# A change to a kernel

A Trainium2 kernel in Tile. Each change is traced through the code before it is run; then its result is given, and at the end why.

## The inputs

From the reference program:

~~~python
D_MODEL = 2048
BATCH = 1
SEQ = 512
DEPTH = 1
GMLP_CHUNK = 128
GMLP_GROUPS = 4
GMLP_GROUP_DIM = 128
GMLP_WIDTH = GMLP_GROUPS * GMLP_GROUP_DIM
DN_HEADS = 8
DN_HEAD_DIM = 128
DN_WIDTH = DN_HEADS * DN_HEAD_DIM
DN_CONV = 4
DN_CHUNK = 64
XA_HEADS = 4
XA_HEAD_DIM = 128
XA_WIDTH = XA_HEADS * XA_HEAD_DIM
N_MEM = 256
MIX_WIDTH = GMLP_WIDTH + DN_WIDTH + XA_WIDTH
EPS = 1e-6
SEG_WIDTHS = (GMLP_WIDTH, GMLP_WIDTH, GMLP_WIDTH,
              DN_WIDTH, DN_WIDTH, DN_WIDTH, DN_WIDTH, DN_HEADS, DN_HEADS,
              XA_WIDTH, XA_WIDTH)
IN_WIDTH = sum(SEG_WIDTHS)
SPLIT_POINTS = tuple(sum(SEG_WIDTHS[:i + 1]) for i in range(len(SEG_WIDTHS) - 1))
CHUNK = 64
Q_BLOCK = 128
HEAD_DIM = 128
D_MIX = D_MODEL
D_SB = D_MIX // 2
D_CH = D_MIX - D_SB
N_HEADS_SB = D_SB // HEAD_DIM
N_HEADS_CH = D_CH // HEAD_DIM
LEFT_CHUNKS = 8
BAND = LEFT_CHUNKS + 1
REL_CLIP = 256
N_REL = REL_CLIP + CHUNK
D_IN = 4 * D_SB + 4 * D_CH
NORM_EPS = 1e-6
NEG_BIG = -1e30
def setup_inputs(seed=0):
    out = dict(first_inputs(seed))
    for name, value in second_inputs(seed + 1).items():
        if name != "x":
            out[name + "_2"] = value
    return out
def setup_inputs(seed=0):
    import zlib
    import numpy as np
    out = dict(_drawn_inputs(seed))
    spreads = {}
    factors = {'gmlp_ln_g': 4.169,
     'gmlp_ln_b': 3.996,
     'gmlp_bs': 3.055,
     'mem_norm_g': 8.0,
     'norm_g_2': 6.546,
     'q_norm_g_2': 8.0,
     'k_norm_g_2': 8.0,
     'rel_bias_2': 8.0}
    for name, (base, spread) in spreads.items():
        noise = np.random.default_rng([zlib.crc32(name.encode()), seed]).standard_normal(out[name].shape)
        drawn = base * np.exp(spread * noise) if base else spread * noise
        out[name] = __import__('jax').numpy.asarray(drawn.astype(out[name].dtype))
    for name, factor in factors.items():
        out[name] = (out[name] * factor).astype(out[name].dtype)
    return out
~~~

## The kernel

This version passes the check below. Parts that the changes do not touch are left out, as marked.

~~~python
import math
import numpy as np
import concourse.bass as bass
import concourse.tile as tile
from concourse import mybir
F32 = mybir.dt.float32
F32R = mybir.dt.float32r
AF = mybir.ActivationFunctionType
ALU = mybir.AluOpType
AX = mybir.AxisListType
P = 128
S = 512
D = 2048
KT = D // P
TB = S // P
M = 256
MB = M // P
EPS = 1e-6
HD = 128
SCALE = HD ** -0.5
C_GU, C_GV, C_GZ, C_DQ, C_DK, C_DV, C_DZ = 0, 512, 1024, 1536, 2560, 3584, 4608
C_AB, C_CQ, C_CZ = 5632, 5648, 6160
NB = 2
# ... lines 24 to 31 left out
B_SQ, B_SK, B_SV, B_SG, B_CQ, B_CK, B_CV, B_CG = (1024 * _i for _i in range(8))
class Ctx:
    pass
class Task:
    def __init__(self, gen, ready):
        self.gen, self.ready, self.done = gen, ready, False
class Flow:
    def __init__(self):
        self.t, self.tasks, self.at = 0.0, [], {}
    def spawn(self, gen, delay=0.0):
        t = Task(gen, self.t + delay)
        self.tasks.append(t)
        return t
    def _step(self, task):
        try:
            pe, delay = next(task.gen)
            self.t += pe
            task.ready = self.t + delay
        except StopIteration:
            task.done = True
            self.tasks.remove(task)
    def main(self, ns):
        self.t += ns
        for task in list(self.tasks):
            if task.ready <= self.t:
                self._step(task)
    def join(self, *tasks):
        while not all(t.done for t in tasks):
            ready = [t for t in self.tasks if t.ready <= self.t]
            if ready:
                for t in ready:
                    self._step(t)
            else:
                self.t = min(t.ready for t in self.tasks)
    def mark(self, key, delay):
        self.at[key] = self.t + delay
    def after(self, *keys):
        while not all(k in self.at and self.t >= self.at[k] for k in keys):
            yield 0.0, 200.0
def split(nc, hi, lo, src, scale=None, lo_engine=None):
    e = lo_engine or nc.vector
    if scale is None:
        nc.scalar.copy(hi, src)
        e.tensor_tensor(lo, src, hi.bitcast(F32), op=ALU.subtract)
    else:
        nc.scalar.activation(hi, src, AF.Copy, scale=scale)
        e.scalar_tensor_tensor(lo, src, scale, hi.bitcast(F32), op0=ALU.mult, op1=ALU.subtract)
class Weights:
    def __init__(self, nc, raw, hl, ahead):
        self.nc, self.raw, self.hl, self.ahead = nc, raw, hl, ahead
        self.src, self.done, self.made, self.count = [], {}, 0, 0
    def add(self, ap):
        self.src.append(ap)
    def prep(self, upto):
        nc = self.nc
        while self.made < min(upto, len(self.src)):
            i = self.made
            r = self.raw.tile([P, 1024], F32, name=f"wr{i}", tag="wr")
            nc.sync.dma_start(r, self.src[i])
            hi = self.hl.tile([P, 1024], F32R, name=f"wh{i}", tag="wh")
            lo = self.hl.tile([P, 1024], F32R, name=f"wl{i}", tag="wl")
            nc.scalar.copy(hi, r)
            e = nc.gpsimd if i > 16 and i % 2 else nc.vector
            e.tensor_tensor(lo, r, hi.bitcast(F32), op=ALU.subtract)
            self.done[i] = (hi, lo)
            self.made += 1
    def next(self):
        i = self.count
        self.count += 1
        self.prep(i + 1 + self.ahead)
        return self.done.pop(i)
def emit(tc, I, O, dbg=None):
    nc = tc.nc
    from contextlib import ExitStack
    with ExitStack() as st:
        c = Ctx()
        c.nc, c.tc, c.dbg, c.flow = nc, tc, dbg or {}, Flow()
        c.const = st.enter_context(tc.tile_pool(name="const", bufs=1))
        c.act = st.enter_context(tc.tile_pool(name="act", bufs=1))
        raw = st.enter_context(tc.tile_pool(name="wraw", bufs=3))
        hl = st.enter_context(tc.tile_pool(name="whl", bufs=4))
        c.ps = st.enter_context(tc.tile_pool(name="ps", bufs=2, space=bass.MemoryType.PSUM))
        c.dram = st.enter_context(tc.tile_pool(name="dram", bufs=2, space=bass.MemoryType.DRAM))
# ... lines 115 to 118 left out
        c.Ah = [c.act.tile([P, S], F32R, name=f"Ah{k}") for k in range(KT)]
        c.Al = [c.act.tile([P, S], F32R, name=f"Al{k}") for k in range(KT)]
        c.Mt = c.act.tile([P, KT, S], F32, name="Mt")
# ... lines 122 to 126 left out
def dump(c, name, ap, idx=None):
    if name in c.dbg:
        dst = c.dbg[name] if idx is None else c.dbg[name][idx]
        c.nc.scalar.dma_start(dst, ap)
def pool(c, name, bufs):
    return c.tc.tile_pool(name=name, bufs=bufs, reuse_waits="tile")
def ptile(c, tag, name):
    return c.ps.tile([P, 512], F32, name=name, tag=tag)
def constants(c, I):
    nc, p = c.nc, c.const
    c.cols = p.tile([P, 4, KT], F32, name="cols")
    nc.scalar.dma_start(c.cols, I["gcols"])
    c.ident = p.tile([P, P], F32, name="ident")
    nc.gpsimd.dma_start(c.ident, I["consts"][:, 0])
    c.ones = p.tile([P, 1], F32, name="ones")
    nc.gpsimd.memset(c.ones, 1.0)
    c.neg_half = p.tile([P, 16], F32, name="neg_half")
    nc.gpsimd.memset(c.neg_half, -0.5)
    c.row = p.tile([P, S], F32, name="row")
    c.rx = p.tile([P, TB], F32, name="rx")
    c.rI = p.tile([P, P], F32R, name="rI")
    nc.gpsimd.tensor_copy(c.rI, c.ident)
def chunk_constants(c, I, p):
    nc = c.nc
    c.c1 = p
    c.mi = p.tile([P, 64], F32, name="mi")
    nc.scalar.dma_start(c.mi, I["consts"][:, 5, 0:64])
    c.rM1 = p.tile([P, P], F32R, name="rM1")
    c.fold = p.tile([P, 16], F32, name="fold")
    nc.scalar.dma_start(c.fold, I["consts"][:, 9, 0:16])
def rsqrt_small(c, out, in_, eps):
    nc = c.nc
    n = 1
    for d in in_.shape[1:]:
        n *= d
    nc.vector.tensor_scalar(out, in_, eps, None, op0=ALU.add)
    h = c.neg_half[:, :n]
    if len(out.shape) == 3:
        h = h.rearrange("p (a b) -> p a b", a=out.shape[1])
    nc.gpsimd.tensor_tensor(out, out, h, op=ALU.pow)
def split_col(c, p, name, col, n):
    nc = c.nc
    t = p.tile([P, 2, n], F32R, name=name, tag="colsplit", bufs=2)
    nc.vector.tensor_copy(t[:, 0], col)
    nc.vector.tensor_tensor(t[:, 1], col, t[:, 0].bitcast(F32), op=ALU.subtract)
    return t
def row_of(c, out, t, n):
    nc = c.nc
    for b in range(n):
        for i in range(2):
            nc.tensor.matmul(out[:, b * P:(b + 1) * P], lhsT=t[:, i, b:b + 1].to_broadcast([P, P]), rhs=c.rI,
                             start=(i == 0), stop=(i == 1))
def mm3(nc, out, lhs, rhs, start, stop, **kw):
    nc.tensor.matmul(out, lhsT=lhs[0], rhs=rhs[0], start=start, stop=False, **kw)
    nc.tensor.matmul(out, lhsT=lhs[0], rhs=rhs[1], start=False, stop=False, **kw)
    nc.tensor.matmul(out, lhsT=lhs[1], rhs=rhs[0], start=False, stop=stop, **kw)
def cut(pair, sl):
    return pair[0][:, sl], pair[1][:, sl]
def split_tiles(c, p, tag, name, src, n=S, scale=None, bufs=None):
    hi = p.tile([P, n], F32R, name=name + "h", tag=tag + "h", bufs=bufs)
    lo = p.tile([P, n], F32R, name=name + "l", tag=tag + "l", bufs=bufs)
    if len(src.shape) == 3:
        split(c.nc, *(t.rearrange("p (b t) -> p b t", b=src.shape[1]) for t in (hi, lo)), src, scale=scale)
    else:
        split(c.nc, hi, lo, src, scale=scale)
    return hi, lo
def feature(c, rhs_h=None, rhs_l=None, n=S, q=None, after=None):
    rhs_h, rhs_l = rhs_h or c.Ah, rhs_l or c.Al
    q = ptile(c, "m", f"f{c.w.count}") if q is None else q
    for half in range(2):
        wh, wl = c.w.next()
        for kk in range(8):
            k = half * 8 + kk
            mm3(c.nc, q, cut((wh, wl), slice(kk * 128, kk * 128 + 128)), (rhs_h[k], rhs_l[k]), k == 0, k == KT - 1)
            if after:
                after(k)
            c.flow.main(3 * n / 2.4 + 10)
    return q
TAGS = [["x", "x", "m", "m"], ["sc", "sc", "o", "o"]]
# ... lines 206 to 208 left out
    def run(ws, j0):
        for b in range(blocks):
            for n, w in enumerate(ws):
                for kk in range(2):
                    k = 2 * (j0 + n) + kk
                    mm3(c.nc, q[b], cut((lhs_h[k], lhs_l[k]), slice(b * P, b * P + P)),
                        cut(w, slice(kk * 512, kk * 512 + 512)), k == 0, k == KT - 1)
                    c.flow.main(650)
            if each and j0 + len(ws) == 8:
                each(b, q[b])
# ... lines 219 to 227 left out
def first_block(c, I):
    nc, tc, flow = c.nc, c.tc, c.flow
    c.kd = c.dram.tile([P, 4, M], F32, name="kmem", tag="kmem", bufs=1)
    c.vd = c.dram.tile([P, MB, 512], F32, name="vmem", tag="vmem", bufs=1)
    with pool(c, "c1", 1) as c1:
        chunk_constants(c, I, c1)
        with pool(c, "mem", 1) as p:
            memory(c, I, p)
        delta(c, I)
    c.nga = 2
    with pool(c, "gm", 2) as p:
        gates(c, I, p)
# ... lines 240 to 262 left out
def memory(c, I, p):
    nc, flow = c.nc, c.flow
    mh = [p.tile([P, M], F32R, name=f"mh{k}") for k in range(KT)]
    ml = [p.tile([P, M], F32R, name=f"ml{k}") for k in range(KT)]
# ... lines 267 to 275 left out
    acc = p.tile([P, S], F32, name="macc")
    rs = p.tile([P, MB], F32, name="mrs")
    row = p.tile([P, M], F32, name="mrow_s")
    def stats():
        for g in range(8):
            t = p.tile([P, S], F32, name=f"msq{g}", tag="sq", bufs=4)
            nc.scalar.activation(t, c.M[8 + g], AF.Square, scale=D ** -0.5)
            nc.gpsimd.tensor_copy(acc, t) if g == 0 else nc.gpsimd.tensor_tensor(acc, acc, t, op=ALU.add)
            yield 0, 800
        nc.gpsimd.tensor_tensor(acc[:, 0:M], acc[:, 0:M], acc[:, M:], op=ALU.add)
        yield 0, 10000
        q = ptile(c, "x", "mss")
        for b in range(MB):
            nc.tensor.matmul(q[:, b:b + 1], lhsT=acc[:, b * P:(b + 1) * P], rhs=c.ones, start=True, stop=True)
        rsqrt_small(c, rs, q[:, 0:MB], EPS)
        t = split_col(c, p, "mcs", rs, MB)
# ... lines 292 to 306 left out
    def each(b, q):
        if b == 0:
            flow.join(st)
            for i in range(4):
                t = p.tile([P, M], F32, name=f"mk{i}", tag="mk", bufs=2)
                nc.vector.tensor_tensor(t, qs[i], row, op=ALU.mult)
                nc.sync.dma_start(c.kd[:, i], t)
                dump(c, "mk", t, i)
        t = p.tile([P, 512], F32, name=f"mv{b}", tag="mv", bufs=2)
        nc.vector.tensor_scalar(t, q, rs[:, b:b + 1], None, op0=ALU.mult)
        nc.sync.dma_start(c.vd[:, b], t)
# ... lines 318 to 320 left out
def token_norm(c, I, p):
    nc, flow = c.nc, c.flow
    acc = p.tile([P, S], F32, name="xacc")
    for k in range(KT):
# ... lines 325 to 328 left out
        t = p.tile([P, S], F32, name=f"xsq{k}", tag="sq", bufs=4)
        nc.scalar.activation(t, c.M[k], AF.Square, scale=D ** -0.5)
        nc.gpsimd.tensor_copy(acc, t) if k == 0 else nc.gpsimd.tensor_tensor(acc, acc, t, op=ALU.add)
    flow.mark("x", 0)
    yield 0, 5000
    q = ptile(c, "x", "xss")
    for b in range(TB):
        nc.tensor.matmul(q[:, b:b + 1], lhsT=acc[:, b * P:(b + 1) * P], rhs=c.ones, start=True, stop=True)
    rsqrt_small(c, c.rx, q[:, 0:TB], EPS)
    t = split_col(c, p, "xcs", c.rx, TB)
# ... lines 339 to 343 left out
def decay_weights(c, I, p):
    nc = c.nc
    w = p.tile([P, KT, 32], F32, name="abw")
    nc.gpsimd.memset(w, 0.0)
    nc.scalar.dma_start(w[:, :, 0:16], I["w_ab"])
    nc.gpsimd.tensor_tensor(w[:, :, 0:16], w[:, :, 0:16], c.cols[:, 1].unsqueeze(2).to_broadcast([P, KT, 16]), op=ALU.mult)
    return w
def decay_projection(c, w, norm):
    nc = c.nc
    q = ptile(c, "m", "ab")
    for i in range(4):
        for g in range(4):
            k = 4 * i + g
            nc.tensor.matmul(q[g * 32:g * 32 + 32], lhsT=w[:, k], rhs=c.M[k], start=(i == 0), stop=(i == 3), tile_position=(0, g * 32))
        c.flow.main(900)
    c.flow.join(norm)
    c.ab = c.M[0]
    nc.vector.tensor_tensor(c.ab, q, c.row, op=ALU.mult)
NT = 3
def decay(c, I):
    nc = c.nc
    q = ptile(c, "x", "abT")
    for b in range(TB):
        nc.tensor.matmul(q[:, b * 16:(b + 1) * 16], lhsT=c.ab[:, b * P:(b + 1) * P], rhs=c.fold, start=True, stop=True)
    q3 = q[:, 0:TB * 16].rearrange("p (b f) -> p b f", b=TB)
    n = [P, TB, 8]
    small = c.M[1][:, 0:8 * TB * 8].rearrange("p (a b f) -> p a b f", a=8, b=TB)
    cc = c.Mt[:, 2:4].rearrange("p a (b i) -> p (a b) i", b=4)[:, 0:5]
    nc.sync.dma_start(cc[:, 0:4], I["consts"][:, 1:5])
    nc.sync.dma_start(cc[:, 4], I["consts"][:, 8])
    nc.gpsimd.tensor_copy(c.rM1, cc[:, 1])
    a, e, u, d, ru, l, g = (small[:, i] for i in range(7))
    rows = small[:, 7, 0:2]
    nc.sync.dma_start(rows, I["ab_rows"].partition_broadcast(P))
    nc.vector.tensor_tensor(a, q3[:, :, 0:8], rows[:, 0:1].to_broadcast(n), op=ALU.add)
    c.beta = c.c1.tile(n, F32, name="beta")
    nc.scalar.activation(c.beta, q3[:, :, 8:16], AF.Sigmoid)
    nc.scalar.activation(e, a, AF.Abs)
    nc.scalar.activation(e, e, AF.Exp, scale=-1.0)
    nc.vector.tensor_scalar(u, e, 1.0, None, op0=ALU.add)
    nc.vector.tensor_scalar(d, u, -1.0, None, op0=ALU.add)
# ... lines 385 to 390 left out
    al = small[:, 7, 2:3]
    nc.scalar.activation(al, rows[:, 1:2], AF.Exp)
    nc.vector.scalar_tensor_tensor(g, l, -1.0, al.to_broadcast(n), op0=ALU.mult, op1=ALU.mult)
    dump(c, "g", g)
    dump(c, "beta", c.beta)
    c.gh = c.c1.tile(n, F32R, name="gh")
    c.gl = c.c1.tile(n, F32R, name="gl")
    nc.vector.tensor_copy(c.gh, g)
    nc.vector.tensor_tensor(c.gl, g, c.gh.bitcast(F32), op=ALU.subtract)
    c.convw = c.c1.tile([P, 24, 4], F32, name="convw")
    nc.sync.dma_start(c.convw, I["convw"])
    c.dng = c.c1.tile([P, 1], F32, name="dng")
# ... lines 403 to 406 left out
    for i in range(5):
        nc.tensor.matmul(q4[:, i], lhsT=cc[:, i], rhs=g, start=True, stop=True)
    c.eg = c.c1.tile([P, 5, TB, 8], F32, name="eg")
    nc.scalar.activation(c.eg, q4, AF.Exp)
    c.flow.mark("decay", 0)
    yield 450, 0
def delta_decays(c, s):
# ... lines 414 to 418 left out
    for j in range(NB):
        h = s.hb + j
        Gh = p.tile(n4, F32R, name=f"Gh{h}", tag="Gh", bufs=1)
        Gl = p.tile(n4, F32R, name=f"Gl{h}", tag="Gl", bufs=1)
        nc.gpsimd.tensor_tensor(Gh, mi, c.gh.bitcast(F32)[:, :, h:h + 1].to_broadcast(n4), op=ALU.mult)
        nc.gpsimd.tensor_tensor(Gl, mi, c.gl.bitcast(F32)[:, :, h:h + 1].to_broadcast(n4), op=ALU.mult)
        yield 0, 5000
        q = ptile(c, "x", f"df{h}")
        q4 = q[:, 0:256].rearrange("p (b i) -> p b i", b=TB)
        nc.tensor.matmul(q4, lhsT=c.rM1, rhs=Gh, start=True, stop=False)
        nc.tensor.matmul(q4, lhsT=c.rM1, rhs=Gl, start=False, stop=True)
        e = p.tile(n4, F32, name=f"E{h}", tag="E", bufs=3)
        nc.scalar.activation(e, q4, AF.Exp)
        nc.gpsimd.tensor_tensor(e, e, mi, op=ALU.mult)
        s.E.append(e)
        yield 250, 1500
    c.flow.mark(("E", s.hb), 1000)
def chunks(t):
    return t.rearrange("p (b a i) -> p b a i", b=TB, a=2)
def conv(c, p, t, y, out):
    nc = c.nc
    q = scaled_feature(c, p)
    nc.scalar.activation(y, q, AF.Copy, scale=c.convw[:, t, 3:4])
    for s in (1, 2, 3):
        nc.vector.scalar_tensor_tensor(y[:, s:], q[:, :S - s], c.convw[:, t, 3 - s:4 - s], y[:, s:],
                                       op0=ALU.mult, op1=ALU.add)
    nc.scalar.activation(out, chunks(y) if len(out.shape) == 4 else y, AF.Silu)
def delta_features(c, s, tasks):
    nc, p, flow, hb = c.nc, s.p, c.flow, s.hb
    s.KQ = []
    s.AI = p.tile([P, 2, NB, TB, 64], F32, name=f"AI{hb}", tag="AI")
    s.sc = p.tile([P, 7, NB, TB], F32, name=f"sc{hb}", tag="scal")
    for j in range(NB):
        kq = p.tile([P, TB, 4, 64], F32, name=f"kq{hb + j}", tag="kq", bufs=2 * NB)
# ... lines 453 to 464 left out
    for j in range(NB):
        h = hb + j
        v = p.tile([P, S], F32, name=f"v{h}", tag="t", bufs=NT)
# ... lines 468 to 473 left out
def delta_keys(c, s):
# ... lines 475 to 478 left out
    for j in range(NB):
# ... lines 480 to 485 left out
        junk = p.tile([P, P], F32, name=f"jk{h}", tag="r")
        for b in range(TB):
            nc.scalar.activation(junk, q[:, b * P:(b + 1) * P], AF.Square, accum_out=ss[:, b:b + 1])
        nc.vector.tensor_scalar(ss, ss, EPS, None, op0=ALU.add)
        nc.gpsimd.tensor_tensor(rk, ss, c.neg_half[:, 0:TB], op=ALU.pow)
        bt = c.beta[:, :, h]
        nc.vector.tensor_tensor(kds, rk, c.eg[:, 1, :, h], op=ALU.mult)
# ... lines 493 to 495 left out
        kd = p.tile([P, TB, P], F32, name=f"kd{h}", tag="kd", bufs=2 * NB)
# ... lines 497 to 500 left out
        for m, f in enumerate((sA, rk)):
            nc.gpsimd.tensor_tensor(AI[:, m, j], s.E[j], f.unsqueeze(2).to_broadcast(n4), op=ALU.mult)
        yield 900, 0
        pair_products(c, s, j, 0, "kk")
        yield 500, 0
    NU = NB * TB
    AI3 = AI[:, 0].rearrange("p h t i -> p (h t) i")
    d1 = c.dram.tile([4, NU, 32, 32], F32, name=f"d1_{hb}", tag="d1")
    d2 = c.dram.tile([4, NU, 32, 32], F32, name=f"d2_{hb}", tag="d2")
# ... lines 510 to 512 left out
    A = c.Mt[0:4 * NU, 0:2].rearrange("p a (j i) -> p (a j) i", i=32)
    X = c.Mt[0:4 * NU, 2:4].rearrange("p a (j i) -> p (a j) i", i=32)
    tmp = p.tile([4 * NU, 512], F32, name=f"it{hb}", tag="it", bufs=1)
    nc.sync.dma_start(A, d1.rearrange("a u j i -> (a u) j i"))
    nc.gpsimd.memset(X, 0.0)
    nc.gpsimd.memset(X.rearrange("p a b -> p (a b)")[:, ::33], 1.0)
    DA, DX = (bass.AP(t.tensor, t.offset, [t.ap[0], [16 * 33, 2], [32, 16], [1, 16]]) for t in (A, X))
    for j in range(15):
# ... lines 521 to 524 left out
    U, V = X[:, 0:16, 16:], A[:, 16:, 0:16]
    for m in range(0, 16, 2):
        n = [4 * NU, 2, 16, 16 - m]
        t = tmp[:, 0:32 * (16 - m)].rearrange("p (m i j) -> p m i j", m=2, i=16)
        nc.vector.tensor_tensor(t, X[:, m:m + 2, m:16].unsqueeze(2).to_broadcast(n),
                                A[:, m:16, 16:].rearrange("p j i -> p i j").unsqueeze(1).to_broadcast(n), op=ALU.mult)
        nc.vector.tensor_reduce(V[:, m:m + 2], t, axis=AX.X, op=ALU.add, negate=True)
    for i in range(0, 16, 2):
        n = [4 * NU, 16, 2, i + 2]
# ... lines 534 to 538 left out
    s.TT = p.tile([P, NB, TB, 64], F32, name=f"TT{hb}", tag="TT")
    T3 = s.TT.rearrange("p h t i -> p (h t) i")
    nc.gpsimd.memset(s.TT, 0.0)
    for u, pr, co in quarters:
        nc.sync.dma_start(T3[pr, :, co], d2[u].rearrange("u j i -> j u i"))
    TU = p.tile([P, NU, 32], F32, name=f"TU{hb}", tag="TU", bufs=1)
    nc.vector.transpose(TU, T3[:, :, 0:32])
    yield 0, INV
    W = p.tile([P, NU, 32], F32, name=f"iw{hb}", tag="iw", bufs=1)
    q = ptile(c, "x", f"i1_{hb}")[:, 0:NU * 32].rearrange("p (u i) -> p u i", u=NU)
    halves = [(slice(a * 64, a * 64 + 32), slice(a * 64 + 32, a * 64 + 64)) for a in range(2)]
    for a, (lo, hi) in enumerate(halves):
        for u in range(NU):
            nc.tensor.matmul(q[hi, u], lhsT=AI3[lo, u, 32:64], rhs=TU[lo, u], start=True, stop=True,
                             tile_position=(a * 64, a * 64 + 32))
    for lo, hi in halves:
# ... lines 555 to 557 left out
    for a, (lo, hi) in enumerate(halves):
        for u in range(NU):
            nc.tensor.matmul(q[lo, u], lhsT=W[hi, u], rhs=T3[hi, u, 32:64], start=True, stop=True,
                             tile_position=(a * 64 + 32, a * 64))
    for lo, hi in halves:
# ... lines 563 to 566 left out
def pair_products(c, s, j, m, name):
    nc, kq = c.nc, s.KQ[j]
    q = ptile(c, "x", f"{name}{s.hb + j}")[:, 0:256].rearrange("p (b i) -> p b i", b=TB)
    for b in range(TB):
        for a in range(2):
            nc.tensor.matmul(q[a * 64:a * 64 + 64, b], lhsT=kq[:, b, 3 * a], rhs=kq[:, b, (3 * a, 1 + a)[m]], start=True, stop=True)
    nc.vector.tensor_tensor(s.AI[:, m, j], s.AI[:, m, j], q, op=ALU.mult)
def delta_queries(c, s):
# ... lines 575 to 597 left out
def delta_scan(c, s, before):
# ... lines 599 to 602 left out
    KQ, NV, TT, AI, KD = s.KQ, s.NV, s.TT, s.AI, s.KD
    PO = [ptile(c, "o", f"po{hb + j}") for j in range(NB)]
    ot = [p.tile([P, TB, P], F32, name=f"ot{hb + j}", tag="ot", bufs=NB) for j in range(NB)]
    state = [None] * NB
    for n in range(8):
# ... lines 608 to 610 left out
        for j in range(NB):
# ... lines 612 to 614 left out
            if n:
                nc.tensor.matmul(q[j][:, 0:128], lhsT=KQ[j][:, b, 2 * a:2 * a + 2], rhs=state[j], start=True, stop=True)
                rt = p.tile([P, P], F32, name=f"r{h}_{n}", tag="r")
                nc.vector.scalar_tensor_tensor(rt[pa], q[j][pa, 0:128], c.eg[pa, 0, b, h:h + 1], r[j], op0=ALU.mult, op1=ALU.add)
# ... lines 619 to 621 left out
        for j in range(NB):
            h = hb + j
            nc.tensor.matmul(q[j][pa, 128:256], lhsT=TT[pa, j, b], rhs=r[j], start=True, stop=True)
            t = p.tile([P, P], F32, name=f"vn{h}_{n}", tag="vn")
            nc.vector.tensor_scalar(t[pa], q[j][pa, 128:256], s.sc[pa, 4, j, b:b + 1], None, op0=ALU.mult)
            vn.append(t[pa])
        yield 110 * NB, LAT
        for j in range(NB):
            h = hb + j
            if n < 7:
                nc.tensor.matmul(q[j][:, 256:384], lhsT=KD[j][pa, b], rhs=vn[j], start=True, stop=True)
                t = p.tile([P, P], F32, name=f"s{h}_{n}", tag="s", bufs=2 * NB)
                if n:
# ... lines 635 to 638 left out
        for j in range(NB):
            h = hb + j
            w = PO[j][po, b * P:(b + 1) * P]
            nc.tensor.matmul(w, lhsT=AI[pa, 1, j, b], rhs=vn[j], start=True, stop=True)
            if n:
                nc.scalar.copy(ot[j][po, b], q[j][po, 0:128])
# ... lines 645 to 648 left out
    f = p.tile([P, 2, NB, TB], F32, name=f"of{hb}", tag="of")
    for j in range(NB):
        junk = p.tile([P, P], F32, name=f"oj{hb + j}", tag="r")
# ... lines 652 to 663 left out
        nc.scalar.activation(chunks(c.M[4 + h]), chunks(q)[:, :, ::-1], AF.Copy, scale=c.dng)
        dump(c, "ob", c.M[4 + h], h)
        yield 430, 0
LAT = 2200
INV = 52000
CONV = 11000
CONVQ = 11000
OT = 7000
def gates(c, I, p):
    nc, flow = c.nc, c.flow
    xk = c.Mt[:, 12:14].rearrange("p a (h m) -> p (a h) m", m=M)
    xv = c.Mt[:, 14:16]
    nc.sync.dma_start(xk, c.kd)
    nc.sync.dma_start(xv, c.vd)
    c.km = [p.tile([P, 4, M], F32R, name=f"km{i}", bufs=1) for i in "hl"]
    c.vm = [p.tile([P, MB, 512], F32R, name=f"vm{i}", bufs=1) for i in "hl"]
    split(nc, *c.km, xk)
    split(nc, *c.vm, xv)
    tasks = []
    for h in range(4):
        q = split_tiles(c, p, "xq", f"xq{h}", scaled_feature(c, p, SCALE))
        tasks.append(flow.spawn(cross_attention(c, h, p, q, tasks[-1] if tasks else None), 2500))
    s = gmlp(c, I, p)
    for h in range(4):
        flow.join(tasks[h])
        gate(c, p, 12 + h)
    gate(c, p, 10)
    flow.join(s)
    gate(c, p, 11)
    for k in range(KT):
        split(nc, c.Ah[k], c.Al[k], c.M[k])
        dump(c, "mix", c.M[k], k)
def gate(c, p, k):
    nc = c.nc
    t = scaled_feature(c, p)
    nc.scalar.activation(t, t, AF.Silu)
    nc.vector.tensor_tensor(c.M[k], c.M[k], t, op=ALU.mult)
def cross_attention(c, h, p, qhl, before):
    nc = c.nc
    while before and not before.done:
        yield 0, 300
    pr = p.tile([P, TB, M], F32, name=f"xp{h}", tag="xp", bufs=1)
    st = p.tile([P, 3, TB], F32, name=f"xs{h}", tag="xs")
    km = (c.km[0][:, h], c.km[1][:, h])
    for u in range(2):
        q = ptile(c, "x", f"xs{h}_{u}")
        q3 = q.rearrange("p (b m) -> p b m", b=2)
        for v in range(2):
            mm3(nc, q3[:, v], cut(qhl, slice((2 * u + v) * P, (2 * u + v + 1) * P)), km, True, True)
        nc.vector.tensor_reduce(st[:, 0, 2 * u:2 * u + 2], q3, axis=AX.X, op=ALU.max, negate=True)
        for v in range(2):
            b = 2 * u + v
            nc.scalar.activation(pr[:, b], q3[:, v], AF.Exp, bias=st[:, 0, b:b + 1], accum_out=st[:, 1, b:b + 1])
        yield 650, 0
    nc.vector.reciprocal(st[:, 2], st[:, 1])
    nc.vector.tensor_tensor(pr, pr, st[:, 2].unsqueeze(2).to_broadcast([P, TB, M]), op=ALU.mult)
    yield 0, 6000
    th = []
    for m in range(MB):
        q = ptile(c, "x", f"xt{h}_{m}")
        for b in range(TB):
            nc.tensor.transpose(q[:, b * P:(b + 1) * P], pr[:, b, m * P:(m + 1) * P], c.ident)
        th.append(split_tiles(c, p, "xt", f"xt{h}_{m}", q))
        yield 430, 0
    yield 0, 2000
    y = ptile(c, "x", f"xy{h}")
    for m in range(MB):
        mm3(nc, y, tuple(v[:, m, h * P:(h + 1) * P] for v in c.vm), th[m], m == 0, m == MB - 1)
    nc.vector.tensor_copy(c.M[12 + h], y)
    dump(c, "oc", c.M[12 + h], h)
    yield 1300, 0
def gmlp(c, I, p):
    nc, flow = c.nc, c.flow
    ws = p.tile([P, 4, P], F32, name="gws", bufs=1)
    nc.sync.dma_start(ws, I["gws"])
    for g in range(4):
        nc.gpsimd.affine_select(ws[:, g], ws[:, g], pattern=[[1, P]], compare_op=ALU.is_ge, fill=0.0, base=0, channel_multiplier=-1)
    bs = p.tile([P, 4, P], F32, name="gbs", bufs=1)
    nc.sync.dma_start(bs, I["gbs"].partition_broadcast(P))
    ln = p.tile([P, 2, 512], F32, name="gln", bufs=1)
    nc.sync.dma_start(ln, I["gln"].partition_broadcast(P))
    for g in range(4):
        gate(c, p, g)
    v = p.tile([P, TB, 512], F32, name="gv", bufs=1)
    st = p.tile([P, TB, 6], F32, name="gst", bufs=1)
    mv = p.tile([P, TB, 2], F32, name="gmv", bufs=1)
    rs = p.tile([P, TB], F32, name="grs", bufs=1)
    def each(b, q):
        nc.scalar.activation(v[:, b], q, AF.Gelu_apprx_tanh, scale=c.rx[:, b:b + 1])
        nc.vector.bn_stats(st[:, b], v[:, b])
        nc.vector.bn_aggr(mv[:, b], st[:, b])
        rsqrt_small(c, rs[:, b:b + 1], mv[:, b, 1:2], EPS)
        nc.vector.tensor_scalar(v[:, b], v[:, b], mv[:, b, 0:1], rs[:, b:b + 1], op0=ALU.subtract, op1=ALU.mult)
        nc.gpsimd.tensor_tensor(v[:, b], v[:, b], ln[:, 0], op=ALU.mult)
        nc.gpsimd.tensor_tensor(v[:, b], v[:, b], ln[:, 1], op=ALU.add)
    def mix():
        for g in range(4):
            q = ptile(c, "x", f"gs{g}")
            for b in range(TB):
                nc.tensor.matmul(q[:, b * P:(b + 1) * P], lhsT=v[:, b, g * P:(g + 1) * P], rhs=ws[:, g], start=True, stop=True)
            n = [P, TB, P]
            t = p.tile(n, F32, name=f"gs{g}", tag="gt")
            nc.vector.tensor_tensor(t, q.rearrange("p (b t) -> p b t", b=TB), bs[:, g:g + 1].to_broadcast(n), op=ALU.add)
            nc.gpsimd.tensor_tensor(c.M[g], c.M[g], t.rearrange("p b t -> p (b t)"), op=ALU.mult)
            yield 950, 500
    token_group(c, c.Ah, c.Al, TB, 1, each=each)
    return flow.spawn(mix(), 11000)
def boundary(c, I, p):
    nc, flow = c.nc, c.flow
    g1, g1sq = c.cols[:, 3], p.tile([P, KT], F32, name="g1sq", bufs=1)
    nc.vector.tensor_tensor(g1sq, g1, g1, op=ALU.mult)
    acc = c.acc
    xs = []
    def load():
        if len(xs) < KT:
            xs.append(p.tile([P, S], F32, name=f"bx{len(xs)}", tag="bx"))
            nc.sync.dma_start(xs[-1], I["xT"][:, len(xs) - 1])
    def operand(k):
        if k < KT - 1:
            split(nc, c.Ah[k], c.Al[k], c.M[k], scale=c.cols[:, 2, k:k + 1])
    for k in range(3):
        load()
    for k in range(KT):
        load()
        q = feature(c, after=operand if k == KT - 1 else None)
        x = xs[k]
        nc.vector.tensor_tensor(x, x, q, op=ALU.add)
        nc.vector.tensor_scalar(c.M[k], x, g1[:, k:k + 1], None, op0=ALU.mult)
        if k == KT - 1:
            split(nc, c.Ah[k], c.Al[k], c.M[k], scale=c.cols[:, 2, k:k + 1])
        nc.scalar.activation(x, x, AF.Square, scale=D ** -0.5)
        if k:
            nc.gpsimd.tensor_tensor(acc[:, 0], acc[:, 0], x, op=ALU.add)
            nc.vector.scalar_tensor_tensor(acc[:, 1], x, g1sq[:, k:k + 1], acc[:, 1], op0=ALU.mult, op1=ALU.add)
        else:
            nc.gpsimd.tensor_copy(acc[:, 0], x)
            nc.vector.tensor_scalar(acc[:, 1], x, g1sq[:, k:k + 1], None, op0=ALU.mult)
        nc.sync.dma_start(c.y[k], c.M[k])
    m1, m2, r1, r12 = (c.r[:, i] for i in range(4))
    def rest():
        q = ptile(c, "o", "bss")
        for i in range(2):
            for b in range(TB):
                nc.tensor.matmul(q[:, i * TB + b:i * TB + b + 1], lhsT=acc[:, i, b * P:(b + 1) * P], rhs=c.ones, start=True, stop=True)
        rsqrt_small(c, r1, q[:, 0:TB], EPS)
        nc.vector.tensor_tensor(m2, q[:, TB:2 * TB], r1, op=ALU.mult)
        nc.vector.tensor_tensor(m2, m2, r1, op=ALU.mult)
        rsqrt_small(c, r12, m2, EPS)
        nc.vector.tensor_tensor(r12, r12, r1, op=ALU.mult)
        cols = [split_col(c, c.c2, f"bcs{i}", r, TB) for i, r in enumerate((r1, r12))]
        yield 1700, 7000
        for tag, row, t in zip(("o", "sc"), (c.row1, c.row), cols):
            q = ptile(c, tag, f"brow{tag}")
            row_of(c, q, t, TB)
            nc.vector.tensor_copy(row, q)
        yield 860, 0
    return flow.spawn(rest(), 9000)
def second_block(c, I, O):
    nc, tc, flow = c.nc, c.tc, c.flow
    c.y = c.dram.tile([KT, P, S], F32, name="y", tag="y", bufs=1)
    with pool(c, "c2", 1) as c2:
        c.c2 = c2
        c.r = c2.tile([P, 4, TB], F32, name="br")
        c.acc = c2.tile([P, 2, S], F32, name="bacc")
        c.row1 = c.acc[:, 0]
        with pool(c, "bd", 4) as p:
            rest = boundary(c, I, p)
        c.rest = [rest]
        attention(c, I, rest)
        output(c, O)
def attention(c, I, rest):
    nc, tc, flow = c.nc, c.tc, c.flow
    with pool(c, "b2", 2) as p:
        cc = p.tile([P, 4, P], F32, name="cc2", tag="gt")[:, 0:2]
        nc.sync.dma_start(cc, I["consts"][:, 6:8])
        c.rneg = p.tile([P, 3, P], F32R, name="rneg", bufs=1)
        nc.vector.tensor_copy(c.rneg[:, 0:2], cc[:, 0:2])
        nc.vector.tensor_scalar(c.rneg[:, 2], cc[:, 0], 1e30, None, op0=ALU.mult)
        gqk = p.tile([P, 3], F32, name="gqk", bufs=1)
        nc.sync.dma_start(gqk[:, 0:2], I["gqk"])
        nc.vector.scalar_tensor_tensor(gqk[:, 2:3], gqk[:, 0:1], SCALE, gqk[:, 1:2], op0=ALU.mult, op1=ALU.mult)
        c.gqk = gqk[:, 2:3]
        c.qkv = [c.dram.tile([4, P, TB, 512], F32, name=f"qkv{i}", tag=f"qkv{i}", bufs=1) for i in range(3)]
        tasks = []
        for h in range(8):
            if h % 4 == 0:
                token_columns(c, p, 2, h // 4)
            if h >= 2:
                flow.join(tasks[h - 2])
            v = load_columns(c, p, 2, h)
            q = split_tiles(c, p, "q", f"sq{h}", scaled_feature(c, p, SCALE))
            k = split_tiles(c, p, "k", f"sk{h}", scaled_feature(c, p))
            tasks.append(flow.spawn(stick_breaking(c, p, h, q, k, split_values(c, p, h, v), tasks[-1] if tasks else rest), 3500))
        for g in (2, 3):
            for i in (1, 0, 2):
                token_columns(c, p, i, g, i < 2)
            for h in range(4 * g, 4 * g + 4):
                tasks.append(flow.spawn(band_attention(c, I, p, h - 8, tasks[-1])))
        for k in range(KT):
            flow.join(tasks[k])
            gate(c, p, k)
        for k in range(KT):
            split(nc, c.Ah[k], c.Al[k], c.M[k])
def output(c, O):
    nc = c.nc
    with pool(c, "fin", 4) as p:
        ys = []
        def load():
            k = len(ys)
            if k < KT:
                ys.append(p.tile([P, S], F32, name=f"fy{k}", tag="fy"))
                nc.sync.dma_start(ys[k], c.y[k])
                nc.gpsimd.tensor_tensor(ys[k], ys[k], c.row1, op=ALU.mult)
        for k in range(3):
            load()
        for k in range(KT):
            load()
            q = feature(c)
            nc.vector.tensor_tensor(ys[k], ys[k], q, op=ALU.add)
            nc.sync.dma_start(O["out"][k * P:(k + 1) * P], ys[k])
def scaled_feature(c, p, scale=None):
    nc = c.nc
    q = feature(c)
    t = p.tile([P, S], F32, name=f"sf{c.w.count}", tag="ga", bufs=c.nga)
    if scale is None:
        nc.vector.tensor_tensor(t, q, c.row, op=ALU.mult)
    else:
        nc.vector.scalar_tensor_tensor(t, q, scale, c.row, op0=ALU.mult, op1=ALU.mult)
    return t
def token_columns(c, p, i, g, norm=False):
    nc = c.nc
    def each(b, q):
        c.flow.join(*c.rest)
        t = p.tile([P, 512], F32, name=f"tc{i}{g}_{b}", tag="ga", bufs=c.nga)
        nc.vector.tensor_scalar(t, q, c.r[:, 3, b:b + 1], None, op0=ALU.mult)
        if norm:
            t3 = t.rearrange("p (h d) -> p h d", h=4)
            sq = p.tile([P, 512], F32, name=f"tq{i}{g}_{b}", tag="gt")
            m = p.tile([P, 2, 4], F32, name=f"tm{i}{g}_{b}", tag="tm")
            nc.scalar.activation(sq, t, AF.Square, scale=HD ** -0.5)
            nc.vector.tensor_reduce(m[:, 0], sq.rearrange("p (h d) -> p h d", h=4), axis=AX.X, op=ALU.add)
            rsqrt_small(c, m[:, 1], m[:, 0], EPS)
            nc.vector.tensor_tensor(t3, t3, m[:, 1].unsqueeze(2).to_broadcast([P, 4, HD]), op=ALU.mult)
        nc.sync.dma_start(c.qkv[i][g, :, b], t)
    token_group(c, c.Ah, c.Al, TB, 0, each=each)
def load_columns(c, p, i, h):
    r = p.tile([P, TB, P], F32, name=f"lc{i}_{h}", tag=f"lc{i}", bufs=1)
    c.nc.sync.dma_start(r, c.qkv[i][h // 4, :, :, h % 4 * P:(h % 4 + 1) * P])
    return r
def split_values(c, p, h, r):
    vh = p.tile([P, TB, P], F32R, name=f"vh{h}", tag="vh")
    vl = p.tile([P, TB, P], F32R, name=f"vl{h}", tag="vl")
    split(c.nc, vh, vl, r)
    return vh, vl
def stick_breaking(c, p, h, q, k, v, before):
    nc = c.nc
    while before and not before.done:
        yield 0, 300
    groups = ((2, 3), (1,), (0,))
    Z, ZG, T, sps, W = {}, {}, {}, {}, {}
    for g, tag, spare in zip(groups, ("sc", "sc", "o"), ("gt", "gt", "wl")):
        n = sum(S - b * P for b in g)
        zg = ZG[g[0]] = ptile(c, tag, f"sz{h}_{g[0]}")[:, :n]
        t = T[g[0]] = p.tile([P, S], F32, name=f"st{h}_{g[0]}", tag=spare)[:, :n]
        o = 0
        for b in g:
            Z[b] = zg[:, o:o + S - b * P]
            mm3(nc, Z[b], cut(k, slice(b * P, b * P + P)), cut(q, slice(b * P, S)), o == 0, False, skip_group_check=True)
            o += S - b * P
        nc.scalar.activation(t, zg, AF.Abs)
        nc.scalar.activation(t, t, AF.Exp, scale=-1.0)
    for g in groups:
        n = sum(S - b * P for b in g)
        t, zg = T[g[0]], ZG[g[0]]
        nc.scalar.activation(t, t, AF.Ln, bias=1.0)
        nc.vector.scalar_tensor_tensor(t, zg, 0.0, t, op0=ALU.max, op1=ALU.add)
        o = 0
        for b in g:
            nc.gpsimd.affine_select(t[:, o:o + P], t[:, o:o + P], pattern=[[1, P]], compare_op=ALU.is_gt, fill=0.0, base=0, channel_multiplier=-1)
            o += S - b * P
        sp = split_tiles(c, p, f"sp{g[0]}", f"sp{h}_{g[0]}", t, n, bufs=1)
        o = 0
        for b in g:
            sps[b] = cut(sp, slice(o, o + S - b * P))
            o += S - b * P
    def weights(g):
        n = sum(S - b * P for b in g)
        for b in g:
            z = Z[b]
            nc.tensor.matmul(z[:, 0:P], lhsT=c.rI, rhs=c.rneg[:, 2], start=False, stop=False, skip_group_check=True)
            for i in range(2):
                nc.tensor.matmul(z, lhsT=c.rneg[:, 0], rhs=sps[b][i], start=False, stop=(b == TB - 1 and i == 1), skip_group_check=True)
            for b2 in range(b + 1, TB):
                o = (b2 - b) * P
                for i in range(2):
                    nc.tensor.matmul(z[:, o:], lhsT=c.rneg[:, 1], rhs=sps[b2][i], start=False, stop=(b2 == TB - 1 and i == 1),
                                     skip_group_check=True)
        w = p.tile([P, S], F32, name=f"sw{h}_{g[0]}", tag="gt")[:, :n]
        nc.scalar.activation(w, ZG[g[0]], AF.Exp)
        w = split_tiles(c, p, "w", f"sw{h}_{g[0]}", w, n)
        o = 0
        for b in g:
            W[b] = cut(w, slice(o, o + S - b * P))
            o += S - b * P
    def product(b):
        mm3(nc, y[:, b * P:], (v[0][:, b], v[1][:, b]), W[b], b == TB - 1, b == 0, skip_group_check=True)
    y = ptile(c, "o", f"sy{h}")
    yield 4900, SB[0]
    weights(groups[0])
    yield 800, SB[1]
    weights(groups[1])
    yield 1500, SB[2]
    product(3)
    product(2)
    weights(groups[2])
    yield 2800, SB[3]
    product(1)
    yield 500, 0
    product(0)
    nc.vector.tensor_copy(c.M[h], y)
    yield 650, 0
BD = (1500, 4000, 2500, 4500)
SB = (8500, 2000, 2000, 4000)
def blocks(t):
    return t.rearrange("p (b t) -> p b t", b=TB)
def band_attention(c, I, p, h, before):
    nc = c.nc
    while not before.done:
        yield 0, 300
    if h % 4 == 0:
        c.band = [load_columns(c, p, i, 8 + h) for i in range(2)]
        yield 0, 4000
    qk = c.band
    bias = p.tile([P, 512], F32, name=f"cb{h}", tag="cb", bufs=1)
    src = I["rel"]
    nc.sync.dma_start(bias, bass.AP(src.tensor, src.offset + h * 640, [[1, P], [1, 512]]))
    nc.vector.memset(bias[64:128, 448:512], -1e30)
    pair = []
    for i, tag in ((1, "k"), (0, "q")):
        z = ptile(c, "sc", f"c{tag}T{h}")
        for b in range(TB):
            nc.tensor.transpose(z[:, b * P:(b + 1) * P], qk[i][:, b], c.ident)
        pair.append(split_tiles(c, p, tag, f"c{tag}{h}", z if i else blocks(z)[:, :, ::-1], scale=None if i else c.gqk))
    k, q = pair
    if h % 4 < 3:
        c.band = [load_columns(c, p, i, 9 + h) for i in range(2)]
    yield 900, 4000
    v = load_columns(c, p, 2, 8 + h)
    st = p.tile([P, 3, TB], F32, name=f"cs{h}", tag="cs")
    pr = []
    for b in range(TB):
        n = (b + 1) * P
        z = ptile(c, "sc", f"csc{h}_{b}")[:, :n]
        mm3(nc, z, cut(q, slice(b * P, b * P + P)), cut(k, slice(0, n)), True, True)
        tag, m = (("sp2l", 384), ("sp2h", 384), ("sp1h", 384), ("sp0h", 512))[b]
        t = p.tile([P, m], F32, name=f"cp{h}_{b}", tag=tag, bufs=1)[:, :n]
        nc.vector.tensor_tensor(t, z, bias[:, 384 - b * P:], op=ALU.add)
        nc.vector.tensor_reduce(st[:, 0, b:b + 1], t, axis=AX.X, op=ALU.max, negate=True)
        nc.scalar.activation(t, t, AF.Exp, bias=st[:, 0, b:b + 1], accum_out=st[:, 1, b:b + 1])
        nc.vector.reciprocal(st[:, 2, b:b + 1], st[:, 1, b:b + 1])
        nc.vector.tensor_scalar(t, t, st[:, 2, b:b + 1], None, op0=ALU.mult)
        pr.append(t)
        yield 3 * n / 2.4, BD[0]
    v = split_values(c, p, 8 + h, v)
    yield 0, BD[3]
    y = ptile(c, "o", f"cy{h}")
    w = [None] * TB
    def transposed(b):
        n = S - b * P
        t = ptile(c, "sc", f"ct{h}_{b}")[:, :n]
        for u in range(b, TB):
            nc.tensor.transpose(t[:, (u - b) * P:(u - b + 1) * P], pr[u][:, b * P:(b + 1) * P], c.ident)
        w[b] = split_tiles(c, p, "w", f"cw{h}_{b}", t, n)
    def product(b):
        mm3(nc, y[:, b * P:], (v[0][:, b], v[1][:, b]), w[b], b == 0, b == TB - 1, skip_group_check=True)
    transposed(0)
    transposed(1)
    yield 800, BD[1]
    for b in range(TB):
        product(b)
        if b + 2 < TB:
            transposed(b + 2)
        yield (TB - b) * 160 + 200, BD[2] if b + 1 < TB else 0
    nc.vector.tensor_copy(blocks(c.M[8 + h]), blocks(y)[:, :, ::-1])
    yield 160, 0
def feature_tiles(w, starts):
    t = np.stack([w[:, s:s + 128] for s in starts])
    t = t.reshape(len(starts), 2, 8, P, 128).transpose(0, 1, 3, 2, 4)
    return np.ascontiguousarray(t).reshape(len(starts) * 2, P, 1024)
def token_tiles(w, starts):
    t = np.stack([w[:, s:s + 512] for s in starts])
    t = t.reshape(len(starts), 8, 2, P, 512).transpose(0, 1, 3, 2, 4)
    return np.ascontiguousarray(t).reshape(len(starts) * 8, P, 1024)
def by_partition(v):
    return np.ascontiguousarray(v.reshape(KT, P).T)
def constant_arrays():
    i = np.arange(P)
    same = (i[:, None] // 64) == (i[None] // 64)
    out = np.zeros((P, 10, P), np.float32)
    out[:, 0] = np.eye(P)
    out[:, 1] = same & (i[:, None] <= i[None])
    out[:, 2] = same & (i[:, None] > i[None])
    out[:, 3] = i[:, None] < 64
    out[:, 4] = i[:, None] >= 64
    out[:, 5, :64] = (i[:, None] % 64) <= np.arange(64)[None]
    out[:, 6] = -1.0 * (i[:, None] >= i[None])
    out[:, 7] = -1.0
    out[:, 9, :16] = (i[:, None] % 32) == np.arange(16)[None]
    out[:, 8] = np.roll(out[:, 1], 64, axis=1)
    return out
def layout(x, mem, ln_g, w_in, gmlp_ln_g, gmlp_ln_b, gmlp_ws, gmlp_bs, conv_w, dn_a_log, dn_dt_bias, dn_norm_g,
           mem_norm_g, w_mem_kv, w_out, final_g, norm_g_2, w_in_2, q_norm_g_2, k_norm_g_2, rel_bias_2, w_out_2):
    a = {}
    x, mem, w1, wm = x[0], mem[0], w_in[0], w_mem_kv[0]
    a["xT"] = x.T.reshape(KT, P, S).transpose(1, 0, 2)
    a["memT"] = mem.T.reshape(KT, P, M).transpose(1, 0, 2)
    a["gcols"] = np.stack([by_partition(v) for v in (mem_norm_g[0], ln_g[0], norm_g_2[0], final_g)], axis=1)
    a["w_mem"] = np.concatenate([feature_tiles(wm, [128 * h for h in range(4)]), token_tiles(wm, [512])])
    a["w_1f"] = feature_tiles(w1, FEAT1)
    a["w_1v"] = token_tiles(w1, [C_GV])
    a["w_1g"] = feature_tiles(w1, FEAT1B)
    a["w_1o"] = feature_tiles(w_out[0], range(0, D, 128))
    w2 = w_in_2[0]
    parts = []
    for g in range(2):
        parts.append(token_tiles(w2, [B_SV + 512 * g]))
        parts.append(feature_tiles(w2, [s + 128 * h for h in range(4 * g, 4 * g + 4) for s in (B_SQ, B_SK)]))
    for g in range(2):
        parts += [token_tiles(w2, [s + 512 * g]) for s in (B_CK, B_CQ, B_CV)]
    parts.append(feature_tiles(w2, [s + 128 * h for s in (B_SG, B_CG) for h in range(8)]))
    a["w_2"] = np.concatenate(parts)
    a["w_2o"] = feature_tiles(w_out_2[0], range(0, D, 128))
    a["gws"] = gmlp_ws[0].transpose(2, 0, 1)
    a["gbs"] = gmlp_bs[0]
    a["gln"] = np.stack([gmlp_ln_g[0], gmlp_ln_b[0]])
    a["gqk"] = np.stack([q_norm_g_2[0], k_norm_g_2[0]], axis=1)
    a["rel"] = rel_bias_2[0][:, np.clip(511 - np.arange(640), -63, 256) + 63]
    a["w_ab"] = w1[:, C_AB:C_AB + 16].reshape(KT, P, 16).transpose(1, 0, 2)
    a["ab_rows"] = np.stack([dn_dt_bias[0], dn_a_log[0]])
    a["convw"] = conv_w[0].T.reshape(24, P, 4).transpose(1, 0, 2)
    a["dng"] = dn_norm_g[0][:, None]
    a["consts"] = constant_arrays()
    return {k: np.ascontiguousarray(v) for k, v in a.items()}
def kernel(**inputs):
    import concourse.bacc as bacc
    from concourse.bass_utils import run_bass_kernel_spmd
    nc = bacc.Bacc("TRN2", target_bir_lowering=False, num_devices=1)
    arrays = layout(**{k: np.asarray(v) for k, v in inputs.items()})
    ins = {k: nc.dram_tensor("in_" + k, v.shape, mybir.dt.from_np(v.dtype), kind="ExternalInput").ap() for k, v in arrays.items()}
    out = nc.dram_tensor("out_0_dram", (D, S), F32, kind="ExternalOutput").ap()
    with tile.TileContext(nc) as tc:
        emit(tc, ins, {"out": out})
    r = run_bass_kernel_spmd(nc, [{"in_" + k: v for k, v in arrays.items()}], core_ids=[0])
    return np.ascontiguousarray(r.results[0]["out_0_dram"].T).reshape(1, S, D)
~~~

## The check

Each version is built for the chip and then run in the instruction-level simulator with its race detector on. The run must end, and the outputs must be finite and agree with the reference within bounds. A version can fail by a data race, a semaphore race, a deadlock, NaN or inf, wrong values, a read of memory that it has not written, or a refusal by the build. The simulator fills memory that was never written with NaN and refuses most reads of bytes that still belong to an earlier tile. Tile gives a tile its slot at its first write; tiles of one tag take their slots in the order in which the code first writes them, while other ready work may be reordered; a deadlock over slots is found when the kernel is built. The race detector takes semaphore waits and drains, with what follows from them, as order. Queue order serves between TensorE's matmuls and transposes, except in the row-tile case below; on another engine it does not order a compute instruction's write after an earlier compute instruction's read, whatever the distance. It also counts as data races, when nothing orders them, two engines on one PSUM bank and 32-partition quadrant, reads included; two matmuls from different row tiles of one tiling mode into one bank and quadrant; and two Pool instructions in which different Q7 cores both read or both write the same 16 partitions, the cores being counted from each operand's start partition. A wait on an engine's compute instruction covers its earlier compute instructions. Most reads of SBUF or PSUM bytes last written under another tensor's name are refused, padding included.

## Change 1, to the kernel above

~~~diff
--- before.py
+++ after.py
@@ -836,9 +836,8 @@
     with pool(c, "b2", 2) as p:
         cc = p.tile([P, 4, P], F32, name="cc2", tag="gt")[:, 0:2]
         nc.sync.dma_start(cc, I["consts"][:, 6:8])
-        c.rneg = p.tile([P, 3, P], F32R, name="rneg", bufs=1)
-        nc.vector.tensor_copy(c.rneg[:, 0:2], cc[:, 0:2])
-        nc.vector.tensor_scalar(c.rneg[:, 2], cc[:, 0], 1e30, None, op0=ALU.mult)
+        c.rneg = p.tile([P, 2, P], F32R, name="rneg", bufs=1)
+        nc.vector.tensor_copy(c.rneg, cc)
         gqk = p.tile([P, 3], F32, name="gqk", bufs=1)
         nc.sync.dma_start(gqk[:, 0:2], I["gqk"])
         nc.vector.scalar_tensor_tensor(gqk[:, 2:3], gqk[:, 0:1], SCALE, gqk[:, 1:2], op0=ALU.mult, op1=ALU.mult)
@@ -950,7 +949,6 @@
         n = sum(S - b * P for b in g)
         for b in g:
             z = Z[b]
-            nc.tensor.matmul(z[:, 0:P], lhsT=c.rI, rhs=c.rneg[:, 2], start=False, stop=False, skip_group_check=True)
             for i in range(2):
                 nc.tensor.matmul(z, lhsT=c.rneg[:, 0], rhs=sps[b][i], start=False, stop=(b == TB - 1 and i == 1), skip_group_check=True)
             for b2 in range(b + 1, TB):
@@ -960,6 +958,10 @@
                                      skip_group_check=True)
         w = p.tile([P, S], F32, name=f"sw{h}_{g[0]}", tag="gt")[:, :n]
         nc.scalar.activation(w, ZG[g[0]], AF.Exp)
+        o = 0
+        for b in g:
+            nc.gpsimd.affine_select(w[:, o:o + P], w[:, o:o + P], pattern=[[1, P]], compare_op=ALU.is_gt, fill=0.0, base=0, channel_multiplier=-1)
+            o += S - b * P
         w = split_tiles(c, p, "w", f"sw{h}_{g[0]}", w, n)
         o = 0
         for b in g:
~~~

### Trace

1. The diff, hunk by hunk.
- Hunk 1 (`attention`): `c.rneg` shrinks from `[P, 3, P]` to `[P, 2, P]` F32R, pool "b2", bufs=1. One copy from `cc` fills it, and plane 2 (`cc[:, 0] * 1e30`) is removed.
- Hunk 2 (`weights`): the matmul `z[:, 0:P] += c.rI.T @ c.rneg[:, 2]` into the PSUM tiles of tags "sc" and "o" is removed.
- Hunk 3 (`weights`): after the Exp, one GpSimd `affine_select` per block is added, in place on `w[:, o:o + P]` (tag "gt", SBUF), before `split_tiles`.

2. Hunk 1. `cc` is `[P, 2, P]` after `[:, 0:2]`, fully written by the DMA from `consts[:, 6:8]`. The shapes match. The remaining readers use `c.rneg[:, 0]` and `[:, 1]`, both written. SBUF use falls by 512 bytes per partition.

3. Did the removed matmul carry a flag or a wait? Its `start=False, stop=False` opens and closes nothing. In group (2, 3), `Z[2]` is columns 0:256 with start, and `Z[3]` is columns 256:384 without. The Trainium skill, "PSUM — Partial Sum Buffer", states that the first flag clears the bits of the whole bank and that an unflagged matmul overwrites where the bit is clear. The `mm3` calls therefore set every bit before `weights`. The removed matmul was the first write after the Abs and max reads of `zg`. The next matmul writes `z` and reads `sps[b][0]`, which derives from both reads, so the order holds through data.

4. Is the new instruction legal and ordered? `w` is F32 in SBUF, so GpSimd may touch it. Input and output start at partition 0 and span 128, so each core keeps its own 16 partitions. Offsets: group (2, 3) gives o = 0 and 256 with n = 384. Group (1,) gives o = 0 with n = 384, and group (0,) gives o = 0 with n = 512. All were written by the Exp. The two selects of group (2, 3) touch disjoint columns. Tile orders ScalarE Exp, then select, then split. No tile is added, so the slot rotation of "gt" is unchanged.

5. Does the mask cover the same entries? `out[:, 6] = -1.0 * (i[:, None] >= i[None])` added through the identity gave -1e30 at partition p >= column j. `base=0, channel_multiplier=-1, pattern=[[1, P]], is_gt` keeps j - p > 0 and fills 0 for j <= p. The sets are equal, and the final values match wherever Exp is finite.

6. What does Exp now see at masked entries? For key p and query j in the diagonal block, z gains minus the sum over i >= p of `sp[i, j]`. The earlier select zeroed `sp[i, j]` for i >= j. For j <= p every term is zero. The `b2` matmuls write `z[:, o:]` with o >= 128, outside the diagonal block. So Exp reads the raw logit `k·q·SCALE`, with nothing subtracted. At unmasked entries the sum includes softplus(z) >= z, so the exponent stays at or below 0.

7. How large is the raw logit? `q` and `k` come from `scaled_feature`, with no head norm. `gqk` serves only `band_attention`. The operand is scaled by `c.cols[:, 2]`, which is `norm_g_2`, multiplied by 6.546. The drawing of `w_in_2` and the base gain is not printed. With a gain near 1 and weights of variance 1/2048, q and k entries have deviation about 6.5. The logit deviation is then 6.546² × √128 × 128^-0.5 ≈ 42.9. The hi/lo splitting of `q` and `k` fits that sensitivity but does not prove it.

8. fp32 exp overflows above about 88.7, which is 2.07 deviations, or about 1.9% of entries. Masked entries number 128·129/2 = 8256 per block, over 4 blocks and 8 heads, about 264,000. About 5,000 would overflow, some 300 already in head 0, group (2, 3). With deviation halved to 21, the threshold is 4.2 deviations and a few entries still pass it. Only a markedly smaller weight scale avoids inf in `w`.

9. Does the inf travel? The select replaces those entries with 0.0, and every overflowing entry lies in the filled set. The `split` subtraction, where inf - inf would give NaN, comes after the select. If the select substitutes rather than multiplies, the outputs stay finite and correct. The inf still stands in the output of the Exp and in the input of `affine_select`. The Trainium skill does not say whether the simulator stops at a non-finite intermediate. The failure list names inf "on the way".

10. Weighing. No race, slot, build or unwritten-read fault was found: steps 3 and 4 close them. One fault stands. `nc.scalar.activation(w, ZG[g[0]], AF.Exp)` writes inf on every schedule, given the scale estimated in step 7. The case for a pass is that the select erases it before `split_tiles`, and the run tolerates the transient. The forecast is that the inf in `w` is met at the first `weights` call of head 0 and fails the check, with a pass as the main alternative.

Verdict before the run: it produces NaN or inf (chance of passing: 36 in 100).

### Result

The version produced NaN or inf.

~~~text
NonfiniteError: dt.float32@sz0_2_8159_set:[[512, 128], [1, 384]]_acted has 323 nonfinite elements, 0.6571451822916667%
~~~

## Trying a fix

Steps 6, 8 and 10 found it. `sz0_2` is head 0, group (2, 3). `_acted` is the Exp result, with 323 of 128 × 384 entries nonfinite. The exponent needs an upper bound before Exp. Bounding it there keeps the later select and the removed matmul as changed.

~~~diff
--- before.py
+++ after.py
@@ -958,5 +958,6 @@
                                      skip_group_check=True)
         w = p.tile([P, S], F32, name=f"sw{h}_{g[0]}", tag="gt")[:, :n]
-        nc.scalar.activation(w, ZG[g[0]], AF.Exp)
+        nc.vector.tensor_scalar(w, ZG[g[0]], 60.0, None, op0=ALU.min)
+        nc.scalar.activation(w, w, AF.Exp)
         o = 0
         for b in g:
~~~

Exp now sees at most 60, so its largest result is about 1.1e26, finite in fp32. Live exponents are at or below 0 apart from rounding, so the minimum leaves them alone, and the select zeroes the rest before the split. No tile is added. VectorE becomes the reader of `zg` and first writer of `w`, with dependences that Tile tracks. The remaining risks are slot order on "gt" and a later fault not reached before; both look small. Chance of passing: 90 in 100.

The patched version passed the check.

The run confirms that bounding the exponent at 60 removes the non-finite Exp result and that the slots of "gt" still build (the patched version was not run on a chip). The patch cures the fault, since the overflow no longer arises anywhere in `weights`. It leaves the masking matmul out and keeps the later select, and gives up the Exp's direct read of PSUM for one more VectorE instruction per group.

## Why change 1 failed

The message supplies the deciding rule: a non-finite activation result stops the run, before the new `affine_select`. Before the change, the matmul with `rhs=c.rneg[:, 2]` added -1e30 at masked entries, so the Exp gave 0 there. Likely only the checker objects, since `fill=0.0` covers them before `split_tiles`. "ScalarE: Activation LUTs" mentions clamping out-of-range inputs, so a chip's value there need not be inf.

The trace in hindsight. Steps 6 and 8 decided it and hold. One sentence of step 9 is false: the failure list says only "NaN or inf", and the words "on the way" that the step quotes are not in it, so the list did not settle whether an intermediate counts. Step 7 rested on a guess, a base gain near 1 and weight variance 1/2048, since the drawing of `w_in_2` is not printed. The message supports that estimate: step 8 expected "some 300". The doubt in step 9 is settled: the simulator stops at a non-finite activation result without waiting for the select. Whether the select would have erased the inf was not run, because the patched version feeds it finite values only.

To carry over. When a mask moves from an additive bias before an Exp to a fill after it, work out what the Exp reads at the masked entries, using the input gain factors, and compare it with fp32's limit near 88.7. This simulator refuses the non-finite result even when the next instruction would overwrite it.
